# A change to a kernel

A Trainium2 kernel in Tile. Each change is traced through the code before it is run; then its result is given, and at the end why.

## The inputs

From the reference program:

~~~python
D_MODEL = 1024
BATCH = 1
SEQ = 512
DEPTH = 2
N_MIXERS = 2
N_REC_LAYERS = (DEPTH + 1) // 2
N_ATT_LAYERS = DEPTH // 2
EPS = 1e-6
D_RNN = D_MODEL
RG_BLOCKS = 4
RG_BW = D_RNN // RG_BLOCKS
CONV_W = 4
RG_C = 8.0
H_ATT = 16
D_QK = 64
D_V = 64
D_LAT = 128
H_IDX = 8
D_IDX = 64
TOPK_MAX = 256
Q_BLOCK = 128
ATT_SCALE = D_QK ** -0.5
IDX_W_SCALE = (H_IDX ** -0.5) * (D_IDX ** -0.5)
ATT_IN_SPLITS = [H_ATT * D_QK,
                 H_ATT * D_QK + D_LAT,
                 H_ATT * D_QK + D_LAT + H_IDX * D_IDX,
                 H_ATT * D_QK + D_LAT + H_IDX * D_IDX + D_IDX]
ATT_IN_DIM = ATT_IN_SPLITS[-1] + H_IDX
NUM_BUCKETS = 32
MAX_DISTANCE = 128
MAX_EXACT = NUM_BUCKETS // 2
D_FF = 4 * D_MODEL
kernel_name = "hybrid_rglru_dsa_sqrelu_trunk"
_drawn_inputs = setup_inputs
def setup_inputs(seed: int = 0) -> dict:
    key = jax.random.key(seed)
    ks = jax.random.split(key, 24)
    nr, na, L = N_REC_LAYERS, N_ATT_LAYERS, DEPTH
    f32 = jnp.float32
    def nrm(k, shape, scale):
        return jax.random.normal(k, shape, f32) * scale
    u = jax.random.uniform(ks[10], (nr, D_RNN), f32, 0.9, 0.999)
    return {
        "x": jax.random.normal(ks[0], (BATCH, SEQ, D_MODEL), f32),
        "norm_mix_g": 1.0 + nrm(ks[1], (L, D_MODEL), 0.02),
        "norm_mlp_g": 1.0 + nrm(ks[2], (L, D_MODEL), 0.02),
        "final_norm_g": 1.0 + nrm(ks[3], (D_MODEL,), 0.02),
        "rec_w_in": nrm(ks[4], (nr, D_MODEL, 2 * D_RNN), D_MODEL ** -0.5),
        "rec_conv_w": nrm(ks[5], (nr, CONV_W, D_RNN), CONV_W ** -0.5),
        "rec_conv_b": nrm(ks[6], (nr, D_RNN), 0.01),
        "rec_w_a": nrm(ks[7], (nr, RG_BLOCKS, RG_BW, RG_BW), RG_BW ** -0.5),
        "rec_b_a": nrm(ks[8], (nr, D_RNN), 0.01),
        "rec_w_x": nrm(ks[9], (nr, RG_BLOCKS, RG_BW, RG_BW), RG_BW ** -0.5),
        "rec_b_x": nrm(ks[11], (nr, D_RNN), 0.01),
        "rec_lambda": jnp.log(u) - jnp.log1p(-u),
        "rec_w_out": nrm(ks[12], (nr, D_RNN, D_MODEL), D_RNN ** -0.5),
        "att_w_in": nrm(ks[13], (na, D_MODEL, ATT_IN_DIM), D_MODEL ** -0.5),
        "att_kv_norm_g": 1.0 + nrm(ks[14], (na, D_LAT), 0.02),
        "att_w_uk": nrm(ks[15], (na, H_ATT, D_QK, D_LAT), D_LAT ** -0.5),
        "att_w_uv": nrm(ks[16], (na, H_ATT, D_LAT, D_V), D_LAT ** -0.5),
        "att_w_o": nrm(ks[17], (na, H_ATT * D_V, D_MODEL), (H_ATT * D_V) ** -0.5),
        "rel_bias": nrm(ks[18], (NUM_BUCKETS, H_ATT), 0.2),
        "mlp_w_up": nrm(ks[19], (L, D_MODEL, D_FF), D_MODEL ** -0.5),
        "mlp_w_down": nrm(ks[20], (L, D_FF, D_MODEL), D_FF ** -0.5),
    }
def setup_inputs(seed=0):
    import zlib
    import numpy as np
    out = dict(_drawn_inputs(seed))
    spreads = {}
    factors = {'norm_mix_g': 3.211,
     'final_norm_g': 2.981,
     'rec_conv_b': 2.992,
     'rec_b_a': 8.0,
     'rec_b_x': 8.0,
     'att_kv_norm_g': 8.0,
     'rel_bias': 3.512}
    for name, (base, spread) in spreads.items():
        noise = np.random.default_rng([zlib.crc32(name.encode()), seed]).standard_normal(out[name].shape)
        drawn = base * np.exp(spread * noise) if base else spread * noise
        out[name] = __import__('jax').numpy.asarray(drawn.astype(out[name].dtype))
    for name, factor in factors.items():
        out[name] = (out[name] * factor).astype(out[name].dtype)
    return out
~~~

## The kernel

This version passes the check below. Parts that the changes do not touch are left out, as marked.

~~~python
import math
from contextlib import ExitStack
import numpy as np
import concourse.bass as bass
import concourse.tile as tile
from concourse import mybir
from concourse.masks import make_identity
from concourse._compat import with_exitstack
F32 = mybir.dt.float32
F32R = mybir.dt.float32r
BF16 = mybir.dt.bfloat16
AF = mybir.ActivationFunctionType
ALU = mybir.AluOpType
P = 128
S = 512
D = 1024
KT = D // P
FF = 4096
NFF = FF // P
CH = 16
NH = 16
NPAIR = NH // 2
H_IDX = 8
D_IDX = 64
EPS = 1e-6
IDX_SCALE = (H_IDX ** -0.5) * (D_IDX ** -0.5)
NEG = -1.0e38
NEG_SCORE = -3.0e38
TOPK = 128
WR = 3
WH = 4
NB = 70
NWARM = 10
LO_POOL = {97, 98, 99, 101} | set(range(103, 117))
SCORE_POOL = {(1, 4), (1, 5), (1, 6), (2, 6), (2, 7)}
V_DVE = {(0, 1), (0, 2)}
ATT_HEAD = ("q q M q F p1 p1 q L3 q L1 L2 p1 q p2 p2 L0 p2 p1 k0 k1 p2 p1 p1 q A1 A0 v00 v01 p1 v02 n0 k2 n1 v03 q "
            "p2 p1 p1000")
ATT_LOOP = "KAa0Bk1b2xyzeGnfgm"
V_ITER = 6
WO_ITER = 4
BL = 2
TL = 2
VL = 1
PRM = {}
_off = 0
for _n, _w in (("g_mix0", 8), ("g_mlp0", 8), ("g_mix1", 8), ("g_mlp1", 8), ("g_fin", 8),
               ("conv_w", 32), ("conv_b", 8), ("b_a", 8), ("b_x", 8), ("lam", 8), ("kvg", 1)):
    PRM[_n] = (_off, _w)
    _off += _w
NPRM = _off
A_KIWI, A_QI, A_C, A_Q = 0, 1, 5, 6
def lin_units(w, kts, mts, lead=2):
    kts = list(kts)
    mts = list(mts)
    units = []
    ng = len(kts) // 8
    if lead:
        grp = mts[:lead]
        for g in range(ng - 1):
            for m in grp:
                units.append((w, [(k, m) for k in kts[g * 8:g * 8 + 8]]))
        last = kts[(ng - 1) * 8:]
        blocks = [(k, m) for m in grp for k in last[:6]]
        blocks += [(k, m) for k in last[6:] for m in grp]
        for i in range(lead):
            units.append((w, blocks[i * 8:i * 8 + 8]))
    for m in mts[lead:]:
        for g in range(ng):
            units.append((w, [(k, m) for k in kts[g * 8:g * 8 + 8]]))
    return units
def build_plan():
    plan = {}
    seq = []
    def add(name, units):
        plan[name] = (len(seq), units)
        seq.extend(units)
    add("xr0", [("w_in", [(k, m) for k in (2 * i, 2 * i + 1) for m in range(8, 12)]) for i in range(4)])
# ... lines 79 to 87 left out
    add("ga2", lin_units("w_in", range(8), range(2, 8), 0))
    add("w_out", lin_units("w_out", range(8), range(8), 3))
    for l in range(2):
        if l == 1:
            add("a_idx", lin_units("w_att", range(8), range(0, 5)))
            add("a_c", lin_units("w_att", range(8), [A_C], 0))
            add("uk", [("uk", [(0, j) for j in range(g * 8, g * 8 + 8)]) for g in range(2)])
            add("a_q", lin_units("w_att", range(8), range(A_Q, A_Q + 8), 0))
            add("uv", [("uv", [(0, j) for j in range(8)])])
            add("w_o", lin_units("w_o", range(8), range(8), 3))
        for c in range(2):
            add(f"up{l}{c}", lin_units(f"up{l}", range(8), range(c * CH, c * CH + CH), 2 if c == 0 else 0))
            add(f"dn{l}{c}", lin_units(f"dn{l}", range(c * CH, c * CH + CH), range(8), 2))
    return plan, seq
PLAN, SEQ = build_plan()
NU = len(SEQ)
@with_exitstack
def tile_trunk(ctx: ExitStack, tc: tile.TileContext, xT, wu, prm, bias, out):
    nc = tc.nc
    cpool = ctx.enter_context(tc.tile_pool(name="cpool", bufs=1))
    big = ctx.enter_context(tc.tile_pool(name="big", bufs=NB))
    wraw = ctx.enter_context(tc.tile_pool(name="wraw", bufs=WR))
    whl = ctx.enter_context(tc.tile_pool(name="whl", bufs=WH))
    small = ctx.enter_context(tc.tile_pool(name="small", bufs=4))
    psum = ctx.enter_context(tc.tile_pool(name="psum", bufs=8, space=bass.MemoryType.PSUM))
    cnt = [0]
    def bt(dt, name):
        cnt[0] += 1
        return big.tile([P, S], dt, tag="b", name=f"{name}_{cnt[0]}")
    def pt(name):
        cnt[0] += 1
        return psum.tile([P, S], F32, tag="ps", name=f"{name}_{cnt[0]}")
    def st(w, name):
        cnt[0] += 1
        return small.tile([P, w], F32, tag=f"s{w}", name=f"{name}_{cnt[0]}")
    warm = bt(BF16, "warm")
    nc.vector.memset(warm, 0.0)
    wps = pt("warm")
    for _ in range(NWARM):
        nc.tensor.matmul(wps, lhsT=warm[:, :P], rhs=warm, start=True, stop=True)
    x = [cpool.tile([P, S], F32, name=f"x{k}") for k in range(KT)]
    prm_sb = cpool.tile([P, NPRM], F32, name="prm_sb")
    nc.scalar.dma_start(prm_sb, prm)
    pre_raw = {}
    def pc(name, j):
        o = PRM[name][0] + j
        return prm_sb[:, o:o + 1]
    ident = cpool.tile([P, P], F32, name="ident")
    make_identity(nc, ident)
    ones = cpool.tile([P, P], F32, name="ones")
    nc.gpsimd.memset(ones, 1.0)
    ones_r = cpool.tile([P, P], F32R, name="ones_r")
    nc.vector.tensor_copy(ones_r, ones)
    inv_d = cpool.tile([P, 2], F32, name="inv_d")
    nc.gpsimd.memset(inv_d[:, 0:1], 1.0 / D)
    nc.gpsimd.memset(inv_d[:, 1:2], 1.0 / P)
    identb = cpool.tile([P, P], BF16, name="identb")
    nc.vector.tensor_copy(identb, ident)
    prepped = {}
    state = {"next": 0}
    def lo_engine(u):
        return nc.gpsimd if u in LO_POOL else nc.vector
    UK0 = PLAN["uk"][0]
    def load_raw(u):
        raw = wraw.tile([P, 1024], F32, tag="raw", name=f"raw_{u}")
        if u == 0:
            nc.sync.dma_start(raw[:, :S], wu[u][:, :S])
            nc.sync.dma_start(x[0], xT[:, 0])
            nc.sync.dma_start(raw[:, S:], wu[u][:, S:])
        else:
            nc.sync.dma_start(raw, wu[u])
        return raw
    def prep(u):
        raw = pre_raw.pop(u) if u in pre_raw else load_raw(u)
        if UK0 <= u < UK0 + 2:
            h = []
            l = []
            for j in range(2):
                hh = bt(F32R, "ukh")
                nc.scalar.copy(hh, raw[:, j * S:(j + 1) * S])
                ll = bt(F32R, "ukl")
                nc.gpsimd.tensor_sub(ll, raw[:, j * S:(j + 1) * S], hh)
                h.append(hh)
                l.append(ll)
            prepped[u] = (h, l)
            return
        wh = whl.tile([P, 1024], F32R, tag="wh", name=f"wh_{u}")
        wl = whl.tile([P, 1024], F32R, tag="wl", name=f"wl_{u}")
        for c in ((slice(0, S), slice(S, 2 * S)) if u == 0 else (slice(0, 2 * S),)):
            nc.scalar.copy(wh[:, c], raw[:, c])
            lo_engine(u).tensor_sub(wl[:, c], raw[:, c], wh[:, c])
        prepped[u] = (wh, wl)
    def prep_to(n):
        while state["next"] < min(n, NU):
            prep(state["next"])
            state["next"] += 1
        for u in range(state["next"], min(n + RA, NU)):
            if u not in pre_raw:
                pre_raw[u] = load_raw(u)
    LA = WH - 1
    RA = 1
    WO0 = PLAN["w_o"][0]
    def unit(u):
        n = u + 1 + LA
        if u < WO0:
            n = min(n, WO0)
        prep_to(n)
        return prepped.pop(u)
    def mm3(ps, wh, wl, xh, xl, first, last):
        nc.tensor.matmul(ps, lhsT=wh, rhs=xh, start=first, stop=False)
        nc.tensor.matmul(ps, lhsT=wh, rhs=xl, start=False, stop=False)
        nc.tensor.matmul(ps, lhsT=wl, rhs=xh, start=False, stop=last)
    class Phase:
        def __init__(self, name, xh, xl, k0=0):
            self.u, self.units = PLAN[name]
            self.xh, self.xl, self.k0 = xh, xl, k0
            self.i = 0
            self.total = {}
            for _, blocks in self.units:
                for _, m in blocks:
                    self.total[m] = self.total.get(m, 0) + 1
            self.seen = {}
            self.acc = {}
        def step(self):
            wh, wl = unit(self.u + self.i)
            done = []
            for b, (k, m) in enumerate(self.units[self.i][1]):
                if m not in self.acc:
                    self.acc[m] = pt("mm")
                    self.seen[m] = 0
                c = slice(b * P, (b + 1) * P)
                self.seen[m] += 1
                mm3(self.acc[m], wh[:, c], wl[:, c], self.xh[k - self.k0], self.xl[k - self.k0],
                    self.seen[m] == 1, self.seen[m] == self.total[m])
                if self.seen[m] == self.total[m]:
                    done.append((m, self.acc.pop(m)))
            self.i += 1
            return done
        def run(self, evac, hooks=None):
            for i in range(len(self.units)):
                for m, ps in self.step():
                    evac(m, ps)
                for fn in (hooks or {}).get(i, ()):
                    fn()
    def split(src, name, lo=None):
        h = bt(F32R, name + "h")
        nc.vector.tensor_copy(h, src)
        l = bt(F32R, name + "l")
        (lo or nc.vector).tensor_sub(l, src, h)
        return h, l
    class Norm:
        def __init__(self, g):
            self.g = g
            self.xh = [None] * KT
            self.xl = [None] * KT
            self.acc = None
        def feed(self, k):
            self.feed_split(k)
            self.feed_sq(k)
        def feed_split(self, k):
            if self.g is not None:
                h = bt(F32R, "xh")
                nc.scalar.activation(h, x[k], AF.Identity, scale=pc(self.g, k))
                l = bt(F32R, "xl")
                nc.vector.scalar_tensor_tensor(out=l, in0=x[k], scalar=pc(self.g, k), in1=h,
                                               op0=ALU.mult, op1=ALU.subtract)
                self.xh[k] = h
                self.xl[k] = l
        def feed_sq(self, k):
            sq = bt(F32, "sq")
            nc.scalar.square(sq, x[k])
            if self.acc is None:
                self.acc = sq
            else:
                nc.gpsimd.tensor_add(self.acc, self.acc, sq)
        def mean(self):
            return tok_mean([self.acc], 0)
    def tok_mean(accs, col, ts=range(4)):
        ps = pt("st")
        for t in ts:
            for i, acc in enumerate(accs):
                nc.tensor.matmul(ps[:, t:t + 1], lhsT=acc[:, t * P:(t + 1) * P],
                                 rhs=inv_d[:, col:col + 1], start=(i == 0), stop=(i == len(accs) - 1))
        return ps
    def rsqrt_tok(m, w=4):
        s = st(w, "sq")
        nc.scalar.sqrt(s, m)
        y = st(w, "y")
        nc.vector.reciprocal(y, s)
        t = st(w, "t")
        nc.vector.tensor_mul(t, y, y)
        nc.vector.scalar_tensor_tensor(out=t, in0=t, scalar=-0.5, in1=m, op0=ALU.mult, op1=ALU.mult)
        nc.vector.scalar_tensor_tensor(out=y, in0=t, scalar=1.5, in1=y, op0=ALU.add, op1=ALU.mult)
        return y
    def diag(y, act=False):
        yh = small.tile([P, 4], F32R, tag="yh", name=f"yh_{cnt[0]}", bufs=1)
# ... lines 284 to 299 left out
    def bcast(dg, name):
        ps = pt("bc")
        nc.tensor.matmul(ps, lhsT=ones_r, rhs=dg[0], start=True, stop=False)
        nc.tensor.matmul(ps, lhsT=ones_r, rhs=dg[1], start=False, stop=True)
        b = bt(F32, name)
        nc.scalar.copy(b, ps)
        return b
    def mean_eps(ps):
        m = st(4, "me")
        nc.vector.tensor_scalar(out=m, in0=ps[:, 0:4], scalar1=EPS, scalar2=None, op0=ALU.add)
        return m
# ... lines 311 to 331 left out
    def softplus_lam():
# ... lines 333 to 335 left out
        ab = st(8, "ab")
        nc.vector.tensor_max(ab, nl, lam)
        e = st(8, "e")
        nc.scalar.activation(e, ab, AF.Exp, scale=-1.0)
        den = st(8, "den")
        nc.vector.tensor_scalar(out=den, in0=e, scalar1=2.0, scalar2=None, op0=ALU.add)
        rden = small.tile([P, 8], F32, tag="rden", name="rden")
        nc.vector.reciprocal(rden, den)
        sv = small.tile([P, 8], F32, tag="sv", name="sv")
        nc.vector.tensor_mul(sv, e, rden)
        s2 = small.tile([P, 8], F32, tag="s2", name="s2")
        nc.vector.tensor_mul(s2, sv, sv)
        qv = small.tile([P, 8], F32, tag="qv", name="qv")
# ... lines 349 to 352 left out
        mx = small.tile([P, 8], F32, tag="mx", name="mx")
        nc.vector.tensor_scalar(out=mx, in0=nl, scalar1=0.0, scalar2=None, op0=ALU.max)
        c8 = cpool.tile([P, 8], F32, name="c8")
        nc.vector.scalar_tensor_tensor(out=c8, in0=qv, scalar=2.0, in1=mx, op0=ALU.mult, op1=ALU.add)
        nc.vector.tensor_scalar(out=c8, in0=c8, scalar1=8.0, scalar2=None, op0=ALU.mult)
        c8n = cpool.tile([P, 8], F32, name="c8n")
# ... lines 359 to 370 left out
        for mt, ps in items:
# ... lines 372 to 389 left out
    blk = {}
    def gates_mm(n):
        u0, _ = PLAN[f"g{n}"]
# ... lines 393 to 402 left out
        blk[n] = {"ps": prs}
# ... lines 404 to 415 left out
        blk[n] = {"r": rr, "i": ii}
    def gates_i(n):
        for mi in range(2):
            nc.vector.tensor_mul(blk[n]["i"][mi], blk[n]["i"][mi], xc[2 * n + mi])
# ... lines 420 to 432 left out
    def gates_s2(n):
        for a, th, a2 in blk[n]["a"]:
            nc.vector.scalar_tensor_tensor(out=th, in0=a2, scalar=1.0, in1=th, op0=ALU.add, op1=ALU.mult)
    def gates_s3(n):
        for mi in range(2):
            nc.scalar.sqrt(blk[n]["a"][mi][1], blk[n]["a"][mi][1])
    def gates_s4(n):
        for mi in range(2):
            m = 2 * n + mi
            a, th, _ = blk[n]["a"][mi]
            nc.vector.tensor_mul(th, th, blk[n]["i"][mi])
            h = bt(F32, "hs")
            nc.vector.tensor_tensor_scan(out=h, data0=a, data1=th, initial=0.0, op0=ALU.mult, op1=ALU.add)
            hs[m] = h
        blk.pop(n)
    GA = 0.044715
    GC = math.sqrt(2.0 / math.pi)
    gz = {}
    def ga_g(m, ps):
        g = bt(F32, "g")
        nc.vector.tensor_mul(g, ps, rbx["r"])
        gz[m] = [g, None]
    def ga_sq(m):
        z = bt(F32, "z")
        nc.scalar.square(z, gz[m][0])
        gz[m][1] = z
    def ga_z(m):
        g, z = gz[m]
        nc.vector.scalar_tensor_tensor(out=z, in0=z, scalar=1.0 / GA, in1=g, op0=ALU.add, op1=ALU.mult)
    def ga_tanh(m):
        z = gz[m][1]
        nc.scalar.activation(z, z, AF.Tanh, scale=GC * GA)
    def ga_gh(m):
        g = gz[m][0]
        nc.vector.scalar_tensor_tensor(out=g, in0=g, scalar=0.5, in1=hs[m], op0=ALU.mult, op1=ALU.mult)
    def ga_y(m):
        g, z = gz.pop(m)
        nc.vector.scalar_tensor_tensor(out=z, in0=z, scalar=1.0, in1=g, op0=ALU.add, op1=ALU.mult)
        yh[m] = bt(F32R, "yh")
        nc.scalar.copy(yh[m], z)
        gz[m] = z
    def ga_yl(m):
        yl[m] = bt(F32R, "yl")
        nc.vector.tensor_sub(yl[m], gz.pop(m), yh[m])
    def evs(d, fn):
        for m, ps in d:
            fn(m, ps)
    pst = pt("st")
    def sq_mm(k):
        for t in range(4):
            nc.tensor.matmul(pst[:, t:t + 1], lhsT=sqa[k][:, t * P:(t + 1) * P], rhs=inv_d[:, 0:1],
                             start=(k == 0 and t == 0), stop=(k == KT - 1 and t == 3))
    def ga_step(ph):
        evs(ph.step(), ga_g)
# ... lines 487 to 557 left out
    def residual(nx):
        def ev(m, ps):
            nc.vector.tensor_add(x[m], x[m], ps)
            nx.feed(m)
        return ev
    nx = Norm("g_mlp0")
    Phase("w_out", yh, yl).run(residual(nx))
    def mlp(l, nin, nout):
# ... lines 566 to 568 left out
        def ev_up(m, ps):
            t = bt(F32, "t")
            nc.scalar.activation(t, ps, AF.Relu)
            h = bt(F32R, "hh")
            nc.scalar.square(h, t)
            nc.gpsimd.tensor_mul(t, t, t)
            lo = bt(F32R, "hl")
            nc.vector.tensor_sub(lo, t, h)
            hh.append(h)
            hl.append(lo)
        def mk_dn(c):
            def ev_dn(m, ps):
                t = bt(F32, "t")
                nc.vector.tensor_mul(t, ps, r2[0])
                nc.vector.tensor_add(x[m], x[m], t)
                if c == 1:
                    nout.feed(m)
            return ev_dn
        box = {}
        def st0():
            h = bt(F32R, "ah")
            nc.scalar.copy(h, nin.acc)
            lo = bt(F32R, "al")
            nc.vector.tensor_sub(lo, nin.acc, h)
            box["a"] = (h, lo)
        def st1():
            ps = pt("bc")
            nc.tensor.matmul(ps, lhsT=ones_r, rhs=box["a"][0], start=True, stop=False)
            nc.tensor.matmul(ps, lhsT=ones_r, rhs=box["a"][1], start=False, stop=True)
            r = bt(F32, "r2B")
            nc.vector.tensor_scalar(out=r, in0=ps, scalar1=1.0 / D, scalar2=EPS, op0=ALU.mult, op1=ALU.add)
            nc.vector.reciprocal(r, r)
            r2.append(r)
        for c in range(2):
            hh.clear()
            hl.clear()
            Phase(f"up{l}{c}", nin.xh, nin.xl).run(ev_up, {2: [st0], 4: [st1]} if c == 0 else None)
            ph = Phase(f"dn{l}{c}", list(hh), list(hl), c * CH)
            if l == 0 or c == 0:
# ... lines 608 to 612 left out
    rq = small.tile([P, 4], F32, tag="rq", name="rq")
    rq2 = small.tile([P, 4], F32, tag="rq2", name="rq2")
    ab = {}
    def att_st0():
        m = mean_eps(nx2.mean())
        y = rsqrt_tok(m)
        nc.vector.reciprocal(rq2, m)
        nc.vector.tensor_copy(rq, y)
        ab["d"] = diag(y)
    def att_st1():
        ab["r"] = bcast(ab["d"], "rB1")
        ab["r8"] = bt(F32, "rB8")
        nc.scalar.mul(ab["r8"], ab["r"], 0.125)
    kih = bt(F32R, "kih")
    kil = bt(F32R, "kil")
    wt = cpool.tile([P, 4, 8], F32, name="wt")
    score = {}
    for t in (1, 2, 3):
        score[t] = bt(F32, "score")
        w = (t + 1) * P
        nc.gpsimd.memset(score[t][:, :w], 0.0)
        nc.gpsimd.affine_select(out=score[t][:, t * P:w], in_=score[t][:, t * P:w],
                                compare_op=ALU.is_ge, fill=NEG_SCORE, base=0,
                                pattern=[[-1, P]], channel_multiplier=1)
    mask = {t: cpool.tile([P, (t + 1) * P], BF16, name=f"mask{t}") for t in (1, 2, 3)}
    def idx_head(h, q):
        for t in (1, 2, 3):
            w = (t + 1) * P
            ps = pt("ix")
            lt = q[:, t * P:(t + 1) * P]
            nc.tensor.matmul(ps[:, :w], lhsT=lt, rhs=kih[:, :w], start=True, stop=False)
            nc.tensor.matmul(ps[:, :w], lhsT=lt, rhs=kil[:, :w], start=False, stop=True)
            rl = bt(F32, "rl")
            nc.scalar.activation(rl[:, :w], ps[:, :w], AF.Relu)
            if (t, h) in SCORE_POOL:
                nc.gpsimd.tensor_scalar(out=rl[:, :w], in0=rl[:, :w], scalar1=wt[:, t, h:h + 1], scalar2=1.0,
                                        op0=ALU.mult, op1=ALU.mult)
                nc.gpsimd.tensor_add(score[t][:, :w], score[t][:, :w], rl[:, :w])
            else:
                nc.vector.scalar_tensor_tensor(out=score[t][:, :w], in0=rl[:, :w], scalar=wt[:, t, h:h + 1],
                                               in1=score[t][:, :w], op0=ALU.mult, op1=ALU.add)
    def stack(src, qa, qb, lo):
        nc.scalar.copy(qa[0:64], src[0:64])
        nc.scalar.copy(qb[64:128], src[64:128])
        lo.tensor_sub(qa[64:128], src[0:64], qa[0:64])
        lo.tensor_sub(qb[0:64], src[64:128], qb[64:128])
    qi = {}
    def ev_idx(m, ps):
        if m == A_KIWI:
            ab["kiwi"] = ps
        else:
            qa = bt(F32R, "qia")
            qb = bt(F32R, "qib")
            stack(ps, qa, qb, nc.vector)
            qi[2 * (m - A_QI)] = qa
            qi[2 * (m - A_QI) + 1] = qb
    def ev_kiwi():
            ps = ab["kiwi"]
            rB = ab["r"]
            kf = bt(F32, "kf")
            nc.vector.tensor_mul(kf[0:64], ps[0:64], rB[0:64])
            nc.scalar.copy(kih[0:64], kf[0:64])
            nc.scalar.copy(kih[64:128], kf[0:64])
            nc.vector.tensor_sub(kil[0:64], kf[0:64], kih[0:64])
            nc.vector.tensor_sub(kil[64:128], kf[0:64], kih[0:64])
            raw = bt(F32, "kiwi")
            nc.scalar.copy(raw, ps)
            kw["raw"] = raw
    kw = {}
    def kiwi_w():
            raw = kw["raw"]
            pw = pt("pw")
            for t in range(4):
                nc.tensor.transpose(pw[:, t * P:(t + 1) * P], raw[:, t * P:(t + 1) * P], ident)
            for t in range(4):
                nc.vector.tensor_scalar(out=wt[:, t, :], in0=pw[:, t * P + 64:t * P + 72],
                                        scalar1=rq2[:, t:t + 1], scalar2=IDX_SCALE,
                                        op0=ALU.mult, op1=ALU.mult)
    wk = {}
    def topk_round(grp):
        m8 = {}
        src = {}
        for t in grp:
            w = (t + 1) * P
            m8[t] = st(8, "m8")
            src[t] = wk.get(t, score[t])
            nc.vector.max(out=m8[t], in_=src[t][:, :w])
        for t in grp:
            w = (t + 1) * P
            if t not in wk:
                wk[t] = bt(F32, "work")
            nc.vector.match_replace(out=wk[t][:, :w], in_to_replace=m8[t], in_values=src[t][:, :w],
                                    imm_value=NEG_SCORE)
    def topk_mask(t):
        w = (t + 1) * P
        nc.vector.tensor_tensor(out=wk[t][:, :w], in0=wk[t][:, :w], in1=score[t][:, :w], op=ALU.is_equal)
        nc.scalar.mul(mask[t][:, :w], wk[t][:, :w], NEG)
    def topk_steps():
        for i in range(TOPK // 8):
            topk_round((1, 3 - i % 2))
            yield
        topk_mask(1)
        for _ in range(TOPK // 16):
            topk_round((2, 3))
            yield
        topk_mask(2)
        topk_mask(3)
        yield
    tk = topk_steps()
    def pump(n):
        for _ in range(n):
            next(tk, None)
    cc = []
    cb = {}
    def ev_c(ps):
        sq = bt(F32, "csq")
        nc.scalar.square(sq, ps)
        cb["sq"] = sq
        cb["raw"] = bt(F32, "craw")
        nc.scalar.activation(cb["raw"], ps, AF.Identity, scale=pc("kvg", 0))
    def c_mean():
        pm = tok_mean([cb["sq"]], 1)
        v = st(4, "cv")
        nc.vector.tensor_mul(v, pm[:, 0:4], rq2)
        nc.vector.tensor_scalar(out=v, in0=v, scalar1=EPS, scalar2=None, op0=ALU.add)
        cb["y"] = rsqrt_tok(v)
        nc.vector.tensor_mul(cb["y"], cb["y"], rq)
        cb["d"] = diag(cb["y"], True)
    def c_fin():
        sB = bcast(cb["d"], "sB")
        cf = bt(F32, "cf")
        nc.gpsimd.tensor_mul(cf, cb["raw"], sB)
        h = bt(F32R, "ch")
        nc.scalar.copy(h, cf)
        l = bt(F32R, "cl")
        nc.gpsimd.tensor_sub(l, cf, h)
        cc.extend((h, l))
    def idx2(j):
        for h in (2 * j, 2 * j + 1):
            idx_head(h, qi.pop(h))
    Phase("a_idx", nx2.xh, nx2.xl).run(ev_idx, {
        0: [att_st0],
        1: [att_st1, ev_kiwi],
        2: [kiwi_w, lambda: idx2(0)],
        3: [lambda: idx2(1)],
        4: [lambda: idx2(2), lambda: idx2(3)],
    })
    pump(2)
    for m, ps in Phase("a_c", nx2.xh, nx2.xl).step():
        ev_c(ps)
    pump(4)
    ukh = []
    ukl = []
    for g in range(2):
        h, l = unit(UK0 + g)
        ukh += h
        ukl += l
    qs = []
    def ev_q(m, ps):
        qf = bt(F32, "qf")
        if qs:
            nc.vector.tensor_mul(qf, ps, ab["r8"])
        else:
            nc.scalar.copy(qf, ps)
            nc.gpsimd.tensor_mul(qf, qf, ab["r8"])
        qa = bt(F32R, "qa")
        qb = bt(F32R, "qb")
        stack(qf, qa, qb, nc.gpsimd)
        qs.append((qa, qb))
    vh = {}
    vl = {}
    vw = []
    def v_group(j, t):
        if not vw:
            vw.extend(unit(PLAN["uv"][0]))
        wh, wl = vw
        ps = pt("v")
        tc_ = slice(t * P, (t + 1) * P)
        jc = slice(j * S, (j + 1) * S)
        nc.tensor.matmul(ps, lhsT=cc[0][:, tc_], rhs=wh[:, jc], start=True, stop=False)
        nc.tensor.matmul(ps, lhsT=cc[1][:, tc_], rhs=wh[:, jc], start=False, stop=False)
        nc.tensor.matmul(ps, lhsT=cc[0][:, tc_], rhs=wl[:, jc], start=False, stop=True)
        vf = bt(F32, "vf")
        nc.scalar.copy(vf, ps)
        vh[t, j] = bt(F32R, "vh")
        nc.scalar.copy(vh[t, j], vf)
        vl[t, j] = bt(F32R, "vl")
        (nc.vector if (j, t) in V_DVE else nc.gpsimd).tensor_sub(vl[t, j], vf, vh[t, j])
    ph = Phase("a_q", nx2.xh, nx2.xl)
    kst = {}
    bts = {}
    def load_bias(h):
        b = bt(F32, "bias")
        nc.sync.dma_start(b, bias[:, h])
        nc.gpsimd.affine_select(out=b[:, 3 * P:], in_=b[:, 3 * P:], compare_op=ALU.is_ge, fill=NEG, base=0,
                                pattern=[[-1, P]], channel_multiplier=1)
        bts[h] = b
    kps = {}
    def k_head(h):
        c = slice((h % 4) * P, (h % 4) * P + P)
        ps = pt("k")
        mm3(ps, ukh[h // 4][:, c], ukl[h // 4][:, c], cc[0], cc[1], True, True)
        kps[h] = ps
    def k_ev(h):
        ps = kps.pop(h)
        kh = bt(F32R, "kh")
        nc.scalar.copy(kh, ps)
        kl = bt(F32R, "kl")
        nc.vector.tensor_sub(kl, ps, kh)
        kst[h] = (kh, kl)
    probs = {}
    stat = {}
    def qk(h, part):
        q = qs[h // 2][h % 2]
        kh, kl = kst[h]
        b = bts[h]
        if part == 0:
            sx = small.tile([P, 12], F32, tag="s12", name=f"stat_{h}", bufs=6)
            stat[h] = (sx[:, 0:4], sx[:, 4:8], sx[:, 8:12])
            base = pt("qk")
            sp = bt(F32, "pa")
            probs[h] = {0: sp[:, 0:P], 1: sp[:, P:3 * P]}
        else:
            kst.pop(h)
            bts.pop(h)
        rs, nm, _ = stat[h]
        todo = []
        for t in ((0, 1) if part == 0 else (2, 3)):
            w = (t + 1) * P
            n = max(256, w)
            pst = base[:, t * 256:t * 256 + n] if t < 2 else pt("qk")[:, :n]
            lt = q[:, t * P:(t + 1) * P]
            nc.tensor.matmul(pst, lhsT=lt, rhs=kh[:, :n], start=True, stop=False)
            nc.tensor.matmul(pst, lhsT=lt, rhs=kl[:, :n], start=False, stop=(t == 0))
            if t:
                nc.tensor.matmul(pst, lhsT=identb, rhs=mask[t][:, :n], start=False, stop=True)
            if part:
                probs[h][t] = bt(F32, "pb")[:, :w]
            todo.append((t, w, pst))
        todos[h, part] = (todo, b)
    todos = {}
    def qk_t(h, part):
        rs, nm, _ = stat[h]
        todo, b = todos[h, part]
        for t, w, pst in todo:
            bs = b[:, (3 - t) * P:(3 - t) * P + w]
            nc.vector.tensor_tensor_reduce(out=probs[h][t], in0=pst[:, :w], in1=bs, scale=-1.0, scalar=3.0e38,
                                           op0=ALU.add, op1=ALU.min, accum_out=nm[:, t:t + 1])
    def qk_e(h, part):
        rs, nm, _ = stat[h]
        todo, _ = todos.pop((h, part))
        for t, w, pst in todo:
            nc.scalar.activation(probs[h][t], probs[h][t], AF.Exp, bias=nm[:, t:t + 1], scale=-1.0,
                                 accum_out=rs[:, t:t + 1])
    def norm_p(h, part):
        rs, _, ri = stat[h]
        c = slice(2 * part, 2 * part + 2)
        nc.vector.reciprocal(ri[:, c], rs[:, c])
        for t in ((0, 1) if part == 0 else (2, 3)):
            nc.gpsimd.tensor_scalar(out=probs[h][t], in0=probs[h][t], scalar1=ri[:, t:t + 1], scalar2=1.0,
                                    op0=ALU.mult, op1=ALU.mult)
    pts = {}
    LAY = (((0, 0), (1, 0), (2, 0), (3, 0)),
           ((3, 3), (2, 2), (3, 2)),
           ((1, 1), (2, 1), (3, 1)))
    tps = {}
    def tr(h, i):
        lay = LAY[i]
        ps = pt("tr")
        z = (4 - len(lay)) * P
        for j, (t, s) in enumerate(lay):
            nc.tensor.transpose(ps[:, z + j * P:z + (j + 1) * P], probs[h][t][:, s * P:(s + 1) * P], ident)
        tps[h, i] = ps
    def tr_ev(h, i):
        ps = tps.pop((h, i))
        z = (4 - len(LAY[i])) * P
        th = bt(F32R, "pth")
        tl = bt(F32R, "ptl")
        if i == 1:
            nc.gpsimd.memset(th.bitcast(F32)[:, :z], 0.0)
            nc.gpsimd.memset(tl.bitcast(F32)[:, :z], 0.0)
        nc.scalar.copy(th[:, z:], ps[:, z:])
        nc.vector.tensor_sub(tl[:, z:], ps[:, z:], th[:, z:])
        pts.setdefault(h, []).append((th, tl))
    os_ = []
    def pv_head(h):
        p0, p1, p2 = pts.pop(h)
        j = h // 8
        c = slice((h // 2 % 4) * P, (h // 2 % 4) * P + P)
        ps = pt("o")
        items = ((0, p0, 0, 0), (1, p2, 128, 128), (3, p1, 0, 256), (2, p1, 256, 256))
        for i, (s, pp, mo, o) in enumerate(items):
            for n in range(3):
                nc.tensor.matmul(ps[:, o:], lhsT=(vl if n == 2 else vh)[s, j][:, c], rhs=pp[n % 2][:, mo:mo + S - o],
                                 start=(i == 0 and n == 0), stop=(i == 3 and n == 2))
        ops[h] = ps
    ops = {}
    def pv_ev(h):
        ps = ops.pop(h)
        if h % 2 == 0:
            os_.append((bt(F32R, "oh"), bt(F32R, "ol")))
        oh, ol = os_[h // 2]
        r = slice((h % 2) * 64, (h % 2) * 64 + 64)
        nc.scalar.copy(oh[r], ps[r])
        nc.vector.tensor_sub(ol[r], ps[r], oh[r])
    def q_step():
        for m, ps in ph.step():
            ev_q(m, ps)
    def k_full(h):
        k_head(h)
        k_ev(h)
    def a_full(h):
        qk(h, 0)
        qk_t(h, 0)
        qk_e(h, 0)
    for w in ATT_HEAD.split():
        if w[0] == "p":
            pump(int(w[1:]))
        elif w[0] == "k":
            k_full(int(w[1:]))
        elif w[0] == "A":
            a_full(int(w[1:]))
        elif w[0] == "n":
            norm_p(int(w[1:]), 0)
        elif w[0] == "M":
            c_mean()
        elif w[0] == "F":
            c_fin()
        elif w[0] == "L":
            load_bias(int(w[1:]))
        elif w[0] == "q":
            q_step()
        elif w[0] == "v":
            v_group(int(w[1]), int(w[2]))
    ACTS = {
        "K": (1, k_head), "k": (1, k_ev),
        "A": (0, lambda h: qk(h, 0)), "a": (0, lambda h: qk_t(h, 0)), "e": (0, lambda h: qk_e(h, 0)),
        "n": (0, lambda h: norm_p(h, 0)),
        "B": (-BL, lambda h: qk(h, 1)), "b": (-BL, lambda h: qk_t(h, 1)), "f": (-BL, lambda h: qk_e(h, 1)),
        "m": (-BL, lambda h: norm_p(h, 1)),
        "0": (-BL - TL, lambda h: tr(h, 0)), "1": (-BL - TL, lambda h: tr(h, 1)),
        "2": (-BL - TL, lambda h: tr(h, 2)),
        "x": (-BL - TL, lambda h: tr_ev(h, 0)), "y": (-BL - TL, lambda h: tr_ev(h, 1)),
        "z": (-BL - TL, lambda h: tr_ev(h, 2)),
        "G": (-BL - TL - VL, pv_head), "g": (-BL - TL - VL, pv_ev),
    }
    for i in range(2, NH + BL + TL + VL):
        if i + 2 < NH:
            load_bias(i + 2)
        if V_ITER <= i < V_ITER + 4:
            v_group(1, i - V_ITER)
        if i == WO_ITER:
            prep_to(WO0 + LA)
        for a in ATT_LOOP:
            d, fn = ACTS[a]
            if 0 <= i + d < NH and not (i + d < 2 and a in "Aaen") and not (i + d < 3 and a in "Kk"):
                fn(i + d)
    nx3 = Norm("g_mlp1")
    Phase("w_o", [a for a, _ in os_], [b for _, b in os_]).run(residual(nx3))
    gx = []
    class Final:
        def __init__(self):
            self.acc = None
        def feed(self, k):
            g = bt(F32, "gx")
            nc.gpsimd.tensor_scalar(out=g, in0=x[k], scalar1=pc("g_fin", k), scalar2=1.0,
                                    op0=ALU.mult, op1=ALU.mult)
            gx.append(g)
            sq = bt(F32, "sq")
            nc.scalar.square(sq, x[k])
            if self.acc is None:
                self.acc = sq
                dummy = st(4, "dummy")
                nc.scalar.sqrt(dummy[:, 0:1], ones[:, 0:1])
            else:
                nc.gpsimd.tensor_add(self.acc, self.acc, sq)
    nf = Final()
    ph, ev, r2 = mlp(1, nx3, nf)
    for _ in range(len(ph.units) - 2):
        for m, ps in ph.step():
            ev(m, ps)
    last = [(unit(ph.u + ph.i + j), ph.units[ph.i + j][1]) for j in range(2)]
    gl = bt(F32, "gx")
    gx.append(gl)
    sql = bt(F32, "sq")
    HS = S // 2
    for half in range(2):
        hc = slice(half * HS, (half + 1) * HS)
        ps = pt("mm")[:, :HS]
        n = 0
        for (wh, wl), blocks in last:
            for b, (k, _) in enumerate(blocks):
                c = slice(b * P, (b + 1) * P)
                n += 1
                mm3(ps, wh[:, c], wl[:, c], ph.xh[k - ph.k0][:, hc], ph.xl[k - ph.k0][:, hc], n == 1, n == 16)
        ts = (2 * half, 2 * half + 1)
        cs = slice(2 * half, 2 * half + 2)
        m0 = st(2, "me")
# ... lines 1011 to 1019 left out
        def out_tr(k):
            for t in ts:
                nc.tensor.transpose(tb[t, k // 4][:, (k % 4) * P:(k % 4 + 1) * P], gx[k][:, t * P:(t + 1) * P], ident)
# ... lines 1023 to 1038 left out
def _t5_bucket(n):
    n = max(int(n), 0)
    if n < 16:
        return n
    v = np.log(np.float32(n) / np.float32(16)) / np.float32(math.log(128 / 16)) * np.float32(16)
    return min(16 + int(v), 31)
def _pack(inp):
    f = np.float32
    mats = {}
    mats["w_in"] = inp["rec_w_in"][0]
    mats["w_out"] = inp["rec_w_out"][0]
    mats["w_o"] = inp["att_w_o"][0]
    aw = inp["att_w_in"][0]
    att = np.zeros((D, 14 * P), f)
    att[:, 0:64] = aw[:, 1664:1728]
    att[:, 64:72] = aw[:, 1728:1736]
# ... lines 1055 to 1062 left out
    wx = inp["rec_w_x"][0]
    uk = inp["att_w_uk"][0]
    uv = inp["att_w_uv"][0]
    wu = np.zeros((NU, P, 1024), f)
    for u, (w, blocks) in enumerate(SEQ):
        for b, (k, m) in enumerate(blocks):
            if w == "gates":
                src = (wa if m < 4 else wx)[k]
                mi, ki = (m % 4) // 2, m % 2
                blk = src[ki * P:(ki + 1) * P, mi * P:(mi + 1) * P]
            elif w == "uv":
                blk = np.concatenate([uv[2 * m], uv[2 * m + 1]], axis=1)
            elif w == "uk":
                blk = np.concatenate([uk[m].T, uk[m].T], axis=1)
            else:
                blk = mats[w][k * P:(k + 1) * P, m * P:(m + 1) * P]
            wu[u, :, b * P:(b + 1) * P] = blk
    prm = np.zeros((P, NPRM), f)
    def put(name, a):
        o, w = PRM[name]
        prm[:, o:o + w] = a
    def cols(v):
        return v.reshape(-1, P).T
# ... lines 1086 to 1095 left out
    put("kvg", cols(inp["att_kv_norm_g"][0]))
    bk = np.array([_t5_bucket(d) for d in range(S)])
    dist = np.clip(np.arange(P)[:, None] + 3 * P - np.arange(S)[None, :], 0, S - 1)
    bias = np.ascontiguousarray(inp["rel_bias"][bk[dist]].transpose(0, 2, 1))
    xT = np.ascontiguousarray(inp["x"][0].T.reshape(KT, P, S).transpose(1, 0, 2))
    return {"xT": xT, "wu": wu, "prm": prm, "bias": bias}
def kernel(**inputs):
    import concourse.bacc as _bacc
    from concourse.bass_utils import run_bass_kernel_spmd as _run
    nc = _bacc.Bacc("TRN2", target_bir_lowering=False, num_devices=1)
    packed = _pack({k: np.asarray(v) for k, v in inputs.items()})
    arrays, args = {}, []
    for name in ("xT", "wu", "prm", "bias"):
        a = np.ascontiguousarray(packed[name])
        arrays[f"in_{name}_dram"] = a
        args.append(nc.dram_tensor(f"in_{name}_dram", a.shape, mybir.dt.from_np(a.dtype), kind="ExternalInput").ap())
    args.append(nc.dram_tensor("out_0_dram", (S, D), F32, kind="ExternalOutput").ap())
    with tile.TileContext(nc) as tc:
        tile_trunk(tc, *args)
    r = _run(nc, [arrays], core_ids=[0])
# ... lines 1116 to 1118 left out
~~~

## The check

Each version is built for the chip and then run in the instruction-level simulator with its race detector on. The run must end, and the outputs must be finite and agree with the reference within bounds. A version can fail by a data race, a semaphore race, a deadlock, NaN or inf, wrong values, a read of memory that it has not written, or a refusal by the build. The simulator fills memory that was never written with NaN and refuses most reads of bytes that still belong to an earlier tile. Tile gives a tile its slot at its first write; tiles of one tag take their slots in the order in which the code first writes them, while other ready work may be reordered; a deadlock over slots is found when the kernel is built.

## Change 1, to the kernel above

~~~diff
--- before.py
+++ after.py
@@ -32,15 +32,15 @@
 NB = 70
 NWARM = 10
 LO_POOL = {97, 98, 99, 101} | set(range(103, 117))
-SCORE_POOL = {(1, 4), (1, 5), (1, 6), (2, 6), (2, 7)}
 V_DVE = {(0, 1), (0, 2)}
-ATT_HEAD = ("q q M q F p1 p1 q L3 q L1 L2 p1 q p2 p2 L0 p2 p1 k0 k1 p2 p1 p1 q A1 A0 v00 v01 p1 v02 n0 k2 n1 v03 q "
+ATT_HEAD = ("q q M q F p1 p1 q q L0 p1 q p2 p2 L1 p2 p1 k0 p2 p1 p1 q A0 v00 v01 p1 v02 n0 k1 v03 q "
             "p2 p1 p1000")
-ATT_LOOP = "KAa0Bk1b2xyzeGnfgm"
-V_ITER = 6
-WO_ITER = 4
-BL = 2
-TL = 2
+ATT_LOOP = ("K A a0 a1 T00 B k T01 b0 b1 T02 X00 X02 X01 e0 e1 G1 n0 n1 f0 f1 g1 "
+            "T10 C c0 c1 T11 T12 X10 X12 X11 h0 h1 G0 m0 m1 g0")
+V_ITER = 3
+WO_ITER = 2
+BL = 1
+TL = 1
 VL = 1
 PRM = {}
 _off = 0
@@ -91,7 +91,7 @@
         if l == 1:
             add("a_idx", lin_units("w_att", range(8), range(0, 5)))
             add("a_c", lin_units("w_att", range(8), [A_C], 0))
-            add("uk", [("uk", [(0, j) for j in range(g * 8, g * 8 + 8)]) for g in range(2)])
+            add("uk", [("uk", [(0, j) for j in range(8)])])
             add("a_q", lin_units("w_att", range(8), range(A_Q, A_Q + 8), 0))
             add("uv", [("uv", [(0, j) for j in range(8)])])
             add("w_o", lin_units("w_o", range(8), range(8), 3))
@@ -159,7 +159,7 @@
         return raw
     def prep(u):
         raw = pre_raw.pop(u) if u in pre_raw else load_raw(u)
-        if UK0 <= u < UK0 + 2:
+        if u == UK0:
             h = []
             l = []
             for j in range(2):
@@ -635,37 +635,32 @@
                                 compare_op=ALU.is_ge, fill=NEG_SCORE, base=0,
                                 pattern=[[-1, P]], channel_multiplier=1)
     mask = {t: cpool.tile([P, (t + 1) * P], BF16, name=f"mask{t}") for t in (1, 2, 3)}
-    def idx_head(h, q):
+    HR = (slice(0, 64), slice(64, 128))
+    def rows3(pss, w, lts, rts, last):
+        for n, (lt, rt) in enumerate(((lts[0], rts[0]), (lts[1], rts[0]), (lts[0], rts[1]))):
+            for e in range(2):
+                nc.tensor.matmul(pss[e], lhsT=lt[HR[e]], rhs=rt[HR[e], :w], start=(n == 0), stop=(last and n == 2),
+                                 tile_position=(64 * e, 0))
+    def idx_pair(j):
+        q = qi.pop(j)
         for t in (1, 2, 3):
             w = (t + 1) * P
-            ps = pt("ix")
-            lt = q[:, t * P:(t + 1) * P]
-            nc.tensor.matmul(ps[:, :w], lhsT=lt, rhs=kih[:, :w], start=True, stop=False)
-            nc.tensor.matmul(ps[:, :w], lhsT=lt, rhs=kil[:, :w], start=False, stop=True)
-            rl = bt(F32, "rl")
-            nc.scalar.activation(rl[:, :w], ps[:, :w], AF.Relu)
-            if (t, h) in SCORE_POOL:
-                nc.gpsimd.tensor_scalar(out=rl[:, :w], in0=rl[:, :w], scalar1=wt[:, t, h:h + 1], scalar2=1.0,
-                                        op0=ALU.mult, op1=ALU.mult)
-                nc.gpsimd.tensor_add(score[t][:, :w], score[t][:, :w], rl[:, :w])
-            else:
-                nc.vector.scalar_tensor_tensor(out=score[t][:, :w], in0=rl[:, :w], scalar=wt[:, t, h:h + 1],
+            pss = [pt("ix")[:, :w] for _ in range(2)]
+            rows3(pss, w, [a[:, t * P:(t + 1) * P] for a in q], (kih, kil), True)
+            for e in range(2):
+                nc.scalar.activation(pss[e], pss[e], AF.Relu)
+                nc.vector.scalar_tensor_tensor(out=score[t][:, :w], in0=pss[e], scalar=wt[:, t, 2 * j + e:2 * j + e + 1],
                                                in1=score[t][:, :w], op0=ALU.mult, op1=ALU.add)
-    def stack(src, qa, qb, lo):
-        nc.scalar.copy(qa[0:64], src[0:64])
-        nc.scalar.copy(qb[64:128], src[64:128])
-        lo.tensor_sub(qa[64:128], src[0:64], qa[0:64])
-        lo.tensor_sub(qb[0:64], src[64:128], qb[64:128])
     qi = {}
     def ev_idx(m, ps):
         if m == A_KIWI:
             ab["kiwi"] = ps
         else:
-            qa = bt(F32R, "qia")
-            qb = bt(F32R, "qib")
-            stack(ps, qa, qb, nc.vector)
-            qi[2 * (m - A_QI)] = qa
-            qi[2 * (m - A_QI) + 1] = qb
+            h = bt(F32R, "qih")
+            nc.scalar.copy(h, ps)
+            l = bt(F32R, "qil")
+            nc.vector.tensor_sub(l, ps, h)
+            qi[m - A_QI] = (h, l)
     def ev_kiwi():
             ps = ab["kiwi"]
             rB = ab["r"]
@@ -747,38 +742,27 @@
         l = bt(F32R, "cl")
         nc.gpsimd.tensor_sub(l, cf, h)
         cc.extend((h, l))
-    def idx2(j):
-        for h in (2 * j, 2 * j + 1):
-            idx_head(h, qi.pop(h))
     Phase("a_idx", nx2.xh, nx2.xl).run(ev_idx, {
         0: [att_st0],
         1: [att_st1, ev_kiwi],
-        2: [kiwi_w, lambda: idx2(0)],
-        3: [lambda: idx2(1)],
-        4: [lambda: idx2(2), lambda: idx2(3)],
+        2: [kiwi_w, lambda: idx_pair(0)],
+        3: [lambda: idx_pair(1)],
+        4: [lambda: idx_pair(2), lambda: idx_pair(3)],
     })
     pump(2)
     for m, ps in Phase("a_c", nx2.xh, nx2.xl).step():
         ev_c(ps)
     pump(4)
-    ukh = []
-    ukl = []
-    for g in range(2):
-        h, l = unit(UK0 + g)
-        ukh += h
-        ukl += l
+    ukh, ukl = unit(UK0)
     qs = []
     def ev_q(m, ps):
         qf = bt(F32, "qf")
-        if qs:
-            nc.vector.tensor_mul(qf, ps, ab["r8"])
-        else:
-            nc.scalar.copy(qf, ps)
-            nc.gpsimd.tensor_mul(qf, qf, ab["r8"])
-        qa = bt(F32R, "qa")
-        qb = bt(F32R, "qb")
-        stack(qf, qa, qb, nc.gpsimd)
-        qs.append((qa, qb))
+        nc.vector.tensor_mul(qf, ps, ab["r8"])
+        h = bt(F32R, "qh")
+        nc.scalar.copy(h, qf)
+        l = bt(F32R, "ql")
+        nc.gpsimd.tensor_sub(l, qf, h)
+        qs.append((h, l))
     vh = {}
     vl = {}
     vw = []
@@ -808,60 +792,58 @@
                                 pattern=[[-1, P]], channel_multiplier=1)
         bts[h] = b
     kps = {}
-    def k_head(h):
-        c = slice((h % 4) * P, (h % 4) * P + P)
+    def k_head(p):
+        c = slice((p % 4) * P, (p % 4) * P + P)
         ps = pt("k")
-        mm3(ps, ukh[h // 4][:, c], ukl[h // 4][:, c], cc[0], cc[1], True, True)
-        kps[h] = ps
-    def k_ev(h):
-        ps = kps.pop(h)
+        mm3(ps, ukh[p // 4][:, c], ukl[p // 4][:, c], cc[0], cc[1], True, True)
+        kps[p] = ps
+    def k_ev(p):
+        ps = kps.pop(p)
         kh = bt(F32R, "kh")
         nc.scalar.copy(kh, ps)
         kl = bt(F32R, "kl")
         nc.vector.tensor_sub(kl, ps, kh)
-        kst[h] = (kh, kl)
+        kst[p] = (kh, kl)
     probs = {}
     stat = {}
-    def qk(h, part):
-        q = qs[h // 2][h % 2]
-        kh, kl = kst[h]
-        b = bts[h]
+    def qk(p, part):
+        heads = (2 * p, 2 * p + 1)
+        k = kst[p]
         if part == 0:
-            sx = small.tile([P, 12], F32, tag="s12", name=f"stat_{h}", bufs=6)
-            stat[h] = (sx[:, 0:4], sx[:, 4:8], sx[:, 8:12])
-            base = pt("qk")
-            sp = bt(F32, "pa")
-            probs[h] = {0: sp[:, 0:P], 1: sp[:, P:3 * P]}
-        else:
-            kst.pop(h)
-            bts.pop(h)
-        rs, nm, _ = stat[h]
-        todo = []
-        for t in ((0, 1) if part == 0 else (2, 3)):
+            for h in heads:
+                sx = small.tile([P, 12], F32, tag="s12", name=f"stat_{h}", bufs=6)
+                stat[h] = (sx[:, 0:4], sx[:, 4:8], sx[:, 8:12])
+                sp = bt(F32, "pa")
+                probs[h] = {0: sp[:, 0:P], 1: sp[:, P:3 * P]}
+        base = [pt("qk") for _ in heads]
+        for t in PARTS[part]:
             w = (t + 1) * P
             n = max(256, w)
-            pst = base[:, t * 256:t * 256 + n] if t < 2 else pt("qk")[:, :n]
-            lt = q[:, t * P:(t + 1) * P]
-            nc.tensor.matmul(pst, lhsT=lt, rhs=kh[:, :n], start=True, stop=False)
-            nc.tensor.matmul(pst, lhsT=lt, rhs=kl[:, :n], start=False, stop=(t == 0))
-            if t:
-                nc.tensor.matmul(pst, lhsT=identb, rhs=mask[t][:, :n], start=False, stop=True)
-            if part:
-                probs[h][t] = bt(F32, "pb")[:, :w]
-            todo.append((t, w, pst))
-        todos[h, part] = (todo, b)
+            pss = [b[:, t * 256:t * 256 + n] if t < 2 else b[:, :n] for b in base]
+            rows3(pss, n, [a[:, t * P:(t + 1) * P] for a in qs[p]], k, t == 0)
+            for h, pst in zip(heads, pss):
+                if t:
+                    nc.tensor.matmul(pst, lhsT=identb, rhs=mask[t][:, :n], start=False, stop=True)
+                if part:
+                    probs[h][t] = bt(F32, "pb")[:, :w]
+                todos.setdefault((h, part), []).append((t, w, pst))
+        if part == 2:
+            kst.pop(p)
+            qs[p] = None
+    PARTS = ((0, 1), (2,), (3,))
     todos = {}
     def qk_t(h, part):
         rs, nm, _ = stat[h]
-        todo, b = todos[h, part]
-        for t, w, pst in todo:
+        b = bts[h]
+        for t, w, pst in todos[h, part]:
             bs = b[:, (3 - t) * P:(3 - t) * P + w]
             nc.vector.tensor_tensor_reduce(out=probs[h][t], in0=pst[:, :w], in1=bs, scale=-1.0, scalar=3.0e38,
                                            op0=ALU.add, op1=ALU.min, accum_out=nm[:, t:t + 1])
+        if part == 2:
+            bts.pop(h)
     def qk_e(h, part):
         rs, nm, _ = stat[h]
-        todo, _ = todos.pop((h, part))
-        for t, w, pst in todo:
+        for t, w, _ in todos.pop((h, part)):
             nc.scalar.activation(probs[h][t], probs[h][t], AF.Exp, bias=nm[:, t:t + 1], scale=-1.0,
                                  accum_out=rs[:, t:t + 1])
     def norm_p(h, part):
@@ -921,10 +903,12 @@
     def k_full(h):
         k_head(h)
         k_ev(h)
-    def a_full(h):
-        qk(h, 0)
-        qk_t(h, 0)
-        qk_e(h, 0)
+    def a_full(p):
+        qk(p, 0)
+        for h in (2 * p, 2 * p + 1):
+            qk_t(h, 0)
+        for h in (2 * p, 2 * p + 1):
+            qk_e(h, 0)
     for w in ATT_HEAD.split():
         if w[0] == "p":
             pump(int(w[1:]))
@@ -933,40 +917,48 @@
         elif w[0] == "A":
             a_full(int(w[1:]))
         elif w[0] == "n":
-            norm_p(int(w[1:]), 0)
+            for e in range(2):
+                norm_p(2 * int(w[1:]) + e, 0)
         elif w[0] == "M":
             c_mean()
         elif w[0] == "F":
             c_fin()
         elif w[0] == "L":
-            load_bias(int(w[1:]))
+            for e in range(2):
+                load_bias(2 * int(w[1:]) + e)
         elif w[0] == "q":
             q_step()
         elif w[0] == "v":
             v_group(int(w[1]), int(w[2]))
     ACTS = {
-        "K": (1, k_head), "k": (1, k_ev),
-        "A": (0, lambda h: qk(h, 0)), "a": (0, lambda h: qk_t(h, 0)), "e": (0, lambda h: qk_e(h, 0)),
-        "n": (0, lambda h: norm_p(h, 0)),
-        "B": (-BL, lambda h: qk(h, 1)), "b": (-BL, lambda h: qk_t(h, 1)), "f": (-BL, lambda h: qk_e(h, 1)),
-        "m": (-BL, lambda h: norm_p(h, 1)),
-        "0": (-BL - TL, lambda h: tr(h, 0)), "1": (-BL - TL, lambda h: tr(h, 1)),
-        "2": (-BL - TL, lambda h: tr(h, 2)),
-        "x": (-BL - TL, lambda h: tr_ev(h, 0)), "y": (-BL - TL, lambda h: tr_ev(h, 1)),
-        "z": (-BL - TL, lambda h: tr_ev(h, 2)),
-        "G": (-BL - TL - VL, pv_head), "g": (-BL - TL - VL, pv_ev),
+        "K": (1, 2, k_head), "k": (1, 2, k_ev),
+        "A": (0, 1, lambda p: qk(p, 0)), "a": (0, 1, lambda h: qk_t(h, 0)), "e": (0, 1, lambda h: qk_e(h, 0)),
+        "n": (0, 1, lambda h: norm_p(h, 0)),
+        "B": (-BL, 0, lambda p: qk(p, 1)), "b": (-BL, 0, lambda h: qk_t(h, 1)), "f": (-BL, 0, lambda h: qk_e(h, 1)),
+        "C": (-BL, 0, lambda p: qk(p, 2)), "c": (-BL, 0, lambda h: qk_t(h, 2)), "h": (-BL, 0, lambda h: qk_e(h, 2)),
+        "m": (-BL, 0, lambda h: norm_p(h, 1)),
+        "T": (-BL - TL, 0, tr), "X": (-BL - TL, 0, tr_ev),
+        "G0": (-BL - TL, 0, pv_head), "g0": (-BL - TL, 0, pv_ev),
+        "G1": (-BL - TL - VL, 0, pv_head), "g1": (-BL - TL - VL, 0, pv_ev),
     }
-    for i in range(2, NH + BL + TL + VL):
-        if i + 2 < NH:
-            load_bias(i + 2)
-        if V_ITER <= i < V_ITER + 4:
-            v_group(1, i - V_ITER)
+    for i in range(1, NPAIR + BL + TL + VL):
+        if i + 1 < NPAIR:
+            for e in range(2):
+                load_bias(2 * (i + 1) + e)
+        if V_ITER <= i < V_ITER + 2:
+            for t in range(2):
+                v_group(1, 2 * (i - V_ITER) + t)
         if i == WO_ITER:
             prep_to(WO0 + LA)
-        for a in ATT_LOOP:
-            d, fn = ACTS[a]
-            if 0 <= i + d < NH and not (i + d < 2 and a in "Aaen") and not (i + d < 3 and a in "Kk"):
-                fn(i + d)
+        for a in ATT_LOOP.split():
+            d, lo, fn = ACTS[a] if a in ACTS else ACTS[a[0]]
+            p = i + d
+            if not lo <= p < NPAIR:
+                continue
+            if len(a) == 1:
+                fn(p)
+            else:
+                fn(2 * p + int(a[1]), *map(int, a[2:]))
     nx3 = Norm("g_mlp1")
     Phase("w_o", [a for a, _ in os_], [b for _, b in os_]).run(residual(nx3))
     gx = []
@@ -1073,7 +1065,7 @@
             elif w == "uv":
                 blk = np.concatenate([uv[2 * m], uv[2 * m + 1]], axis=1)
             elif w == "uk":
-                blk = np.concatenate([uk[m].T, uk[m].T], axis=1)
+                blk = np.concatenate([uk[2 * m].T, uk[2 * m + 1].T], axis=1)
             else:
                 blk = mats[w][k * P:(k + 1) * P, m * P:(m + 1) * P]
             wu[u, :, b * P:(b + 1) * P] = blk
~~~

### Trace

1. The diff, in order.
   - Constants: `SCORE_POOL` goes. `ATT_HEAD` and `ATT_LOOP` are rewritten, the latter as space-separated tokens. `BL` and `TL` become 1, `V_ITER` 3, `WO_ITER` 2.
   - `build_plan`: `uk` becomes one unit. `prep`: only `u == UK0` takes the uk branch.
   - `rows3` and `idx_pair` replace `idx_head`, `stack` and `idx2`: two 64-row matmul streams into two `ps` tiles, with Relu in place in PSUM.
   - `ev_idx` and `ev_q` store a high/low pair holding two heads.
   - `k_head`, `k_ev` and `qk` go by pair, `qk` in parts 0, 1 and 2. `qk_t` pops `bts` at part 2.
   - `a_full` and the head tokens go by pair. `ACTS` gains a lower bound, and tokens carry a head digit and a layout digit.
   - The loop runs over pairs. `_pack` packs two heads per uk block.
   - `tr`, `tr_ev`, `pv_head`, `pv_ev`, `LAY` lie between hunks, unchanged.

2. uk data. `blk = np.concatenate([uk[2 * m].T, uk[2 * m + 1].T], axis=1)` is 128 x 128. Eight blocks fill 1024 columns, and `prep` cuts them into `ukh[0]`, `ukh[1]`. `k_head(5)` takes `ukh[1]`, columns 128:256, which is block 5. Its output rows 0:64 are head 10 and rows 64:128 head 11. `ev_q` leaves the same row split, so the operands match.

3. Do the row tiles share a bank? `rows3` writes `pss[0]` from rows 0:64 at `tile_position=(0, 0)` and `pss[1]` from rows 64:128 at (64, 0). Each `pss[e]` comes from its own `pt`, so the concurrent row tiles use different banks. The Trainium skill, "TensorE: Matmul & The Clock Gate", says the row position must match where the operands start, and 0 and 64 do. In part 0, t=0 and t=1 of one head share a bank, but both use the same row tile. The t=0 group ends (`last` is `t == 0`) before the t=1 `start` clears bits, so no partial sum is lost. The full-height mask matmul then joins the open t=1 group.

4. Index scores. `qi[j]` is (high, low), and `kih`, `kil` each carry the same 64 rows twice through `ev_kiwi`. The three products are high·high, low·high and high·low. `nc.scalar.activation(pss[e], pss[e], AF.Relu)` writes fp32 PSUM, legal for that engine. The following vector instruction has one PSUM tensor input, `pss[e]`, and one SBUF tensor input, `score[t]`. Legal.

5. Head trip. `ATT_HEAD` has eight `q` tokens. `F` precedes `k0`, `L0` precedes `A0`, `k0` precedes `A0`, and `n0` follows `A0`. `L1` and `k1` come before the loop, so `A` at i=1 finds `qs[1]`, `kst[1]` and `bts[2]`, `bts[3]`. Closed.

6. Weight slots. The uv unit sits in one of four `wh` slots until `v_group(1, 3)` at i=4. `prep_to(WO0 + LA)` at i=2 adds three units, into slots of consumed a_q units. One plus three is four, so it fits.

7. PSUM slots over one trip: K 1, A 3, after a0 a1 1, T00 2, B 4, k 3, T01 4, b0 b1 2, T02 3, then X frees all. The second half peaks at 3. Eight slots suffice.

8. Stat tiles. `s12` has six slots. Pair i is opened at A while pair i-1 lives until `m0 m1` of the same trip, so four are live.

9. Slots of `b` at i=4 as head 4 is evacuated: vh/vl 16, cc 2, uk 2, qs 10, kst 6, bias 6, pa of pair 4 2, pair 3 4, pair 2 3, pts 12, outputs 4. That is 67 of 70. At i=5, qs falls by 2 and outputs rise by 2. These counts stay under 70, so no cycle shows.

10. Token dispatch. "T00" is not in `ACTS`, so `ACTS["T"]` is used and `fn(2 * p + 0, 0)` is called. "X02" gives `tr_ev(2p, 2)` and "X01" gives `tr_ev(2p, 1)`. "G1" has its own entry and calls `pv_head(2p + 1)`. Indices are in range for p = 0..7.

11. Does the order of the X tokens matter? The old loop had `xyz`, which is layouts 0, 1, 2. The new one has `X00 X02 X01` and `X10 X12 X11`, which is 0, 2, 1. `tr_ev` ends with `pts.setdefault(h, []).append((th, tl))`, storing by call order and not by layout. `pv_head` does `p0, p1, p2 = pts.pop(h)`. So `p1` is now the layout 2 tile and `p2` the layout 1 tile.

12. First trip that meets it: i=2, p=0, h=0.
    - `tr_ev(0, 2)`: `LAY[2]` has three entries, so z = 128. The copies write `th[:, 128:]` and `tl[:, 128:]`. The memset of `[:, :z]` runs only for `i == 1`, so columns 0:128 of this pair have no writer.
    - `tr_ev(0, 1)`: z = 128, columns 0:128 zeroed, the rest (3,3), (2,2), (3,2).
    - `G0` calls `pv_head(0)`. Item `(3, p1, 0, 256)` reads `pp[n % 2][:, 0:256]`, with `p1` the layout 2 tile. Columns 0:128 of its `th` and `tl` are read, and nothing wrote them under that name. With 70 slots and far more tiles issued before, those bytes belong to an earlier tile.

13. Does something else rescue it? In the old order `p1` was layout 1, whose zeros at 0:128 supplied the absent (2,3) block, and `p2` was layout 2, read from column 128. No printed line sorts `pts` or indexes it by layout. Also, item `(1, p2, 128, 128)` would now multiply V block 1 by probabilities of keys 3 and 2, so values would be wrong even with defined bytes. The unwritten read occurs within the same head, for all 16 heads.

14. Weighing. The omitted lines of `_pack`, `build_plan`, `diag` and the others do not touch `pts`. Row tiling, space and slot counts closed above. The certain fault on every schedule is the swapped evacuation order, which makes the PV matmul read 128 columns that were never written. The forecast is a refusal of that read, ahead of any comparison of values.

Verdict before the run: it reads memory that it has not written, or goes out of bounds (chance of passing: 3 in 100).

### Result

The version read memory that it had not written, or went out of bounds.

~~~text
RuntimeError: Attempt to read data for sbuf tensor pth_629_5039 (id: 844) accessed memory that's potentially conflicting with
  - xl_403_3832 (line 116, id: 624)
~~~

## Trying a fix

Step 12 found it: `pth_629` is the layout 2 high tile, read over the unwritten columns 0:128, and `xl_403`, a `Norm` low part, is the earlier tile holding those bytes. Mending the unpacking in `pv_head` covers both heads and keeps the new X order.

~~~diff
--- before.py
+++ after.py
@@ -879,5 +879,5 @@
     os_ = []
     def pv_head(h):
-        p0, p1, p2 = pts.pop(h)
+        p0, p2, p1 = pts.pop(h)
         j = h // 8
         c = slice((h // 2 % 4) * P, (h // 2 % 4) * P + P)
~~~

Both halves of `ATT_LOOP` evacuate layouts 0, 2, 1, so the new unpacking gives `p1` the zero-filled layout 1 tile and `p2` the layout 2 tile, read only from column 128. No tile or write is added, so slot counts stay, and the failing version was already built. The remaining risk is a value or race fault that the refused read hid; the row-tiled products and head packing agree on paper. Chance of passing: 91 in 100.

The patched version passed the check.

The pass confirms the positional swap: the patch cures the fault, adds no order and gives up nothing of the change. Keying `pts` by layout in `tr_ev` and `pv_head`, or restoring the token order, would also mend it. The unpacking still depends on the order of the X tokens. The runs do not show how stale bytes would act on hardware, as the failing version was not run on a chip and the patched one reads none.

## Why change 1 failed

The check decides the case: in most reads, a tile's bytes may be read only after they are written under that tile. Before the change the tokens `xyz` appended layouts 0, 1, 2, the order that `pv_head` unpacked, so the unwritten columns were never addressed. By the code a chip would be harmed too (not run): stale bytes would enter the product, and V block 1 would meet probabilities of keys 3 and 2.

The trace in hindsight. The forecast was right, with the real cause. Steps 11 and 12 decided it, setting append order against positional unpacking and following it to the unread-before columns. The second fault, the wrong key blocks of step 13, is gone in the patched version by the same line. The patched version keeps the head order, the loop order and the pool sizes, so its pass bears out that the slots of steps 6 to 9 suffice, though not each count in them. It also keeps `rows3` and the uk packing, and agrees with the reference with them. For the chip it settles nothing about the row tiles or the full-height mask matmul that follows them into the same bank.

To carry over. When a change reorders calls that append to a list, check whether the consumer unpacks that list by position, and whether each entry holds the data, and has written the columns, for which its new position will be read.
